# A change to a kernel

A Trainium2 kernel in raw Bass. Each change is traced through the code before it is run; then its result is given, and at the end why.

## The inputs

From the reference program:

~~~python
D_MODEL = 1024
BATCH = 1
SEQ = 512
DEPTH = 2
D_MIX = D_MODEL
W_CONV = D_MIX // 4
W_GLA = D_MIX // 4
W_MLA = D_MIX // 4
W_CFM = D_MIX // 4
SC_WIDTH = 3
GLA_HEADS = 4
GLA_DV = W_GLA // GLA_HEADS
GLA_DK = GLA_DV // 2
GLA_LOWRANK = 16
GLA_TAU = 16.0
GLA_CHUNK = 64
MLA_HEADS = 4
MLA_V_DIM = W_MLA // MLA_HEADS
MLA_NOPE = 64
MLA_ROPE = 32
MLA_Q_RANK = 256
MLA_KV_RANK = 128
ROPE_BASE = 10000.0
Q_BLOCK = 128
CFM_WIDTH = 31
D_FF = 2816
FFN_CONV_WIDTH = 3
DN_ALPHA = (2.0 * DEPTH) ** 0.25
DN_BETA = (8.0 * DEPTH) ** -0.25
EPS = 1e-5
SPLIT_SIZES = (
    W_CONV, W_CONV, W_CONV,
    GLA_HEADS * GLA_DK, GLA_HEADS * GLA_DK, W_GLA, W_GLA,
    GLA_LOWRANK, GLA_LOWRANK,
    MLA_Q_RANK, MLA_KV_RANK, MLA_ROPE,
    2 * W_CFM,
)
D_IN = sum(SPLIT_SIZES)
DEPTH_2 = 1
CTX_LEN = 256
GRID_W = 64
MIX_W = 2 * D_MODEL
SSD_HEADDIM = 64
SSD_W = 3 * MIX_W // 4
SSD_HEADS = SSD_W // SSD_HEADDIM
SSD_GROUPS = 4
SSD_HPG = SSD_HEADS // SSD_GROUPS
SSD_STATE = 128
def setup_inputs(seed=0):
    out = dict(first_inputs(seed))
    for name, value in second_inputs(seed + 1).items():
        if name != "x":
            out[name + "_2"] = value
    return out
def setup_inputs(seed=0):
    import zlib
    import numpy as np
    out = dict(_drawn_inputs(seed))
    spreads = {}
    factors = {'b_gla_a': 8.0,
     'g_gla_head': 6.704,
     'g_mla_q': 6.305,
     'g_mla_kv': 4.272,
     'g_cfm_ln': 5.17,
     'b_cfm_ln': 4.92,
     'g_branch': 3.417,
     'ctx_2': 7.158,
     'c_ctx_2': 8.0,
     'b_mod_2': 2.88,
     'norm1_w_2': 5.312,
     'norm2_w_2': 3.384,
     'conv_b_2': 21.996,
     'd_skip_2': 35.232,
     'ssd_norm_w_2': 6.205,
     'pool_scale_2': 2.799,
     'router_b_2': 6.975,
     'b1_2': 24.877,
     'b2_2': 64.0,
     'final_norm_w_2': 8.148}
    for name, (base, spread) in spreads.items():
        noise = np.random.default_rng([zlib.crc32(name.encode()), seed]).standard_normal(out[name].shape)
        drawn = base * np.exp(spread * noise) if base else spread * noise
        out[name] = jnp.asarray(drawn.astype(out[name].dtype))
    for name, factor in factors.items():
        out[name] = (out[name] * factor).astype(out[name].dtype)
    return out
~~~

## The kernel

This version passes the check below. Parts that the changes do not touch are left out, as marked.

~~~python
from contextlib import ExitStack
import numpy as np
import concourse.bass as bass
from concourse import mybir
P = 128
T = 512
TB = T // P
D = 1024
KD = D // P
DEPTH = 2
D_FF = 2816
KF = D_FF // P
HEADS = 4
# ... lines 14 to 23 left out
GRID_W = 64
GRID_ROWS = T // GRID_W
POOL_WINDOWS = (2, 4, 8, 16)
POOL_PAD = max(POOL_WINDOWS) // 2
# ... lines 28 to 32 left out
SSD_HEADS = GROUPS * HPG
HEAD_W = 64
SSD_W = SSD_HEADS * HEAD_W
GW = HPG * HEAD_W
XC = SSD_W // P
# ... lines 38 to 41 left out
SPLITS = 6
# ... lines 43 to 54 left out
RING = 8
TILE = 1024
TWO_PI = 2.0 * np.pi
WORK = 26016
# ... lines 59 to 74 left out
def offsets(spec, start=0):
    out, at = {}, start
# ... lines 77 to 86 left out
PROJ = ["a0", "a1", "gate0", "gate1", "misc", "ckv", "cq0", "cq1", "q", "k",
        "b0", "b1", "c0", "c1", "h0", "h1", "gg0", "gg1"]
SLOT = {n: i for i, n in enumerate(PROJ)}
# ... lines 90 to 93 left out
class Count:
    def __init__(self, key, found, prefix=()):
        self.key, self.found, self.prefix, self.n = key, found, prefix, 0
    def note(self, *name):
        self.found[self.prefix + name] = (self.key, self.n)
    def up(self, *names):
        self.n += 1
        for name in names:
            self.note(*name)
        return 1
# ... lines 104 to 107 left out
def build(nc, io, marks, found):
    with ExitStack() as ctx:
# ... lines 110 to 113 left out
        pe_done, act_done, dve_done = sem("pe_done"), sem("act_done"), sem("dve_done")
# ... lines 115 to 136 left out
        s_tile = [sem(f"weight_slot{r}_loaded") for r in range(RING)]
# ... lines 138 to 144 left out
        ring = sb("ring", [P, RING, TILE])
        hT = sb("hT", [P, KD, T])
        x_at = -(-nc.sbuf_base // 32) * 32
        xT = sb("xT", [P, KD, T])
# ... lines 149 to 160 left out
        work_at = -(-nc.sbuf_base // 32) * 32
# ... lines 162 to 165 left out
        def col(l, name, i=0):
            a = COMMON_AT[name][0] if l is None else at_ + l * LAYER_N + LAYER_AT[name][0]
            return cols[:, a + i:a + i + 1]
# ... lines 169 to 184 left out
        proj = rows(len(PROJ))
        vtok = rows(TB, MIX)
        mixer_start = place[0]
        kc = rows(HEADS)
        qc = rows(HEADS)
# ... lines 190 to 195 left out
        turned_at = place[0]
        turned = rows(2)
        place[0] = turned_at
        qdiag = region(2 * HEADS * T).rearrange("p (d j n) -> p d j n", d=2, j=TB)
        kdec = work[:, mixer_start + 10 * T:mixer_start + 14 * T].rearrange("p (d i s) -> p d i s", d=2, i=NSUB)
        amat23 = work[:, mixer_start + 14 * T:mixer_start + 22 * T].rearrange("p (h j t) -> p h j t", h=2, j=TB)
        place[0] = mixer_start
        dtmp = rows(2)
        khat = region(4 * P).rearrange("p (d r s) -> p d r s", d=2, r=2)
        qhat = region(4 * T).rearrange("p (d r t) -> p d r t", d=2, r=2)
        amat01 = sq[:].rearrange("p (h j) t -> p h j t", h=2)
# ... lines 207 to 212 stand in the diff
        place[0] = 0
        act_hi_ff, act_lo_ff = parts("act_hi_ff", ACT_SLOTS, T), parts("act_lo_ff", ACT_SLOTS, T)
        ubuf = rows(4, T + 2)
        cbuf = rows(4)
# ... lines 217 to 219 left out
        split_parts += [nc.alloc_sbuf_tensor_at(f"split_part{2 + i}", [P, TILE], F32R,
                                                offset=x_at + 4 * (KD * T + i * TILE))[:] for i in range(4)]
        split_hi, split_lo = split_parts[0::2], split_parts[1::2]
        y = xT
        mod_rows = rows(2)
        place[0] = 0
        xtok = rows(TB, SSD_W)
        btok = rows(TB, GROUPS * P)
        y_start = place[0]
        xctx = rows(CB, SSD_W)
# ... lines 230 to 232 left out
        states = rows(2, SSD_W)
        xw_at = place[0]
        xw, xs = region(SSD_W), region(SSD_W)
# ... lines 236 to 246 left out
        hc = work[:, seg_at:seg_at + KD * CTX].rearrange("p (k t) -> p k t", t=CTX)
        conv_x = xw[:, 0:2 * T].rearrange("p (r t) -> p r t", t=T)
        conv_c = xs[:, 0:2 * CTX].rearrange("p (r t) -> p r t", t=CTX)
        pad_x = padc[:].rearrange("p a t -> p (a t)")[:, 0:2 * (T + 4)].rearrange("p (r t) -> p r t", t=T + 4)
# ... lines 251 to 263 stand in the diff
        pool_s = states[:, 1, 0:2 * GRID_ROWS * 80].rearrange("p (r g t) -> p r g t", r=2, g=GRID_ROWS)
        pooled = work[:, xw_at + 2 * T:xw_at + 6 * T].rearrange("p (r t) -> p r t", t=T)
        pool_raw = [a[:].rearrange("p a t -> p (a t)")[:, i * T:(i + 1) * T] for a in (padc, pads) for i in range(2)]
        def squares(width):
# ... lines 268 to 279 left out
        w_parts = [nc.alloc_sbuf_tensor_at(f"w_part{i}", [P, TILE], F32R, offset=x_at + 4 * i * TILE)[:] for i in range(8)]
# ... lines 281 to 314 left out
        block = ctx.enter_context(nc.Block())
        def blocks_but_last(eng):
            return eng.value_load(table[0:1, 2, 0:1], min_val=EXPERTS - 1, max_val=MAX_BLOCKS - 1)
        def when(*name):
# ... lines 319 to 324 stand in the diff
        def own_turn(i, did):
            return i * per_turn(did.key) + (per_turn(did.key) + did.n)
        def per_turn(key):
            return marks[("per_turn", key)][1] if marks is not None else 64
        def tile_at(n):
            return marks[("tile", n)][1] if marks is not None else n
        def bank_of(*name):
            return banks[marks[("bank",) + name][1] if marks is not None else 0]
        @block.sync
        def _(sp):
            sp.dma_start(consts[:], io["consts"]).then_inc(s_const, 16)
            for i in range(4):
                sp.dma_start(xT[:, 2 * i:2 * i + 2, :],
# ... lines 338 to 342 left out
            for n in range(n_tiles):
                if n >= RING:
                    sp.wait_ge(s_used, n + 1 - RING)
                sp.dma_start(ring[:, n % RING, :], io["wstream"][tile_at(n)]).then_inc(s_tile[n % RING], 16)
                if n == RING + 1:
                    sp.wait_ge(dve_done, when("zeros"))
                    zeros = padc[:].rearrange("p a t -> p (a t)")[:, 0:D]
                    sp.dma_start(x_rows[T:, :].rearrange("(g p) d -> p g d", p=P),
                                 zeros.unsqueeze(1).to_broadcast([P, ROWS_X // P - TB, D])).then_inc(s_zero, 16)
            def load(e, t, signal, count):
# ... lines 353 to 358 left out
                sp.dma_start(ring[:, t % RING, :], src).then_inc(s_tile[t % RING], 16)
# ... lines 360 to 379 left out
            sp.wait_ge(dve_done, when("normed", ("final",), KD - 1))
            sp.dma_start(io["out"].rearrange("p (k t) -> p k t", t=T), xT[:]).then_inc(s_out, 16)
            sp.wait_ge(s_out, 16)
        @block.gpsimd
        def _(pool):
            pool.wait_ge(pe_done, when("full", "proj", 0, "cq1"))
            pool.dma_start(y_rows.rearrange("(g p) d -> p g d", p=P),
                           padc[:].rearrange("p a t -> p (a t)")[:, 0:D].unsqueeze(1).to_broadcast(
                               [P, ROWS_X // P, D])).then_inc(s_put, 16)
            did = Count("pool", found)
            for l in range(DEPTH):
                pool.wait_ge(dve_done, when("query", l, HEADS - 1))
                nc.gpsimd.memset(qdiag, 0.0).then_inc(pool_done, did.up(("qdiag_zero", l)))
            pool.wait_ge(pe_done, when("full", "up", DEPTH - 1, KF - 1, 1))
            pool.dma_start(hc, io["ctx"].rearrange("p (k t) -> p k t", t=CTX)).then_inc(s_ctx, 16)
            pool.wait_ge(act_done, when("norm_out", ("ln2", DEPTH - 1), KD - 1))
# ... lines 396 to 401 left out
            for half in range(2):
                for at, name, n in ((0, "b1", 2 * D), (2 * D, "b2", D)):
                    pool.dma_start(biases_raw[half * 32:half * 32 + 32, at:at + n], io[name]).then_inc(s_bias, 16)
# ... lines 405 to 485 left out
        def _(pe):
# ... lines 487 to 489 left out
            def bank(*name):
                if state["job"] % 8 == state["kept"]:
                    state["job"] += 1
                b = state["job"] % 8
                state["job"] += 1
                if holder[b] is not None:
                    pe.wait_ge(*reached("free", *holder[b]))
                holder[b] = name
                found[("bank",) + name] = ("bank", b)
                return banks[b]
            def mm(out, l, r, start, stop, *full):
                ins = nc.tensor.matmul(out, l, r, start=start, stop=stop)
                if full:
                    ins.then_inc(pe_done, did.up(("full",) + full))
                elif state["pending"]:
                    ins.then_inc(s_used, state["pending"])
                    state["pending"] = 0
# ... lines 507 to 512 left out
            def tile():
                if state["stream"] == MOD_AT:
                    state["stream"] += 6 * KD
                state["stream"] += 1
                return loaded(state["stream"] - 1)
            def modulation(c):
                out = bank("mod_rows", c)
                pe.wait_ge(act_done, when("csil"))
                first = state["tile"] % RING
                for j in range(4):
                    loaded(MOD_AT + 4 * c + j)
                whole = min(4, RING - first)
# ... lines 525 to 540 left out
            def used(n=1):
                state["pending"] += n
# ... lines 543 to 568 left out
            def running(kind, tag, src, k, ready):
                if k == 0:
                    state[kind] = bank(kind, tag)
                pe.wait_ge(*reached(*ready, k))
                mm(state[kind][:], ones_d, src[:, k, :], k == 0, k == KD - 1, *((kind, tag) if k == KD - 1 else ()))
# ... lines 574 to 592 left out
            for l in range(DEPTH):
# ... lines 594 to 611 left out
                pe.wait_ge(dve_done, when("normed", ("q", l), 1))
# ... lines 613 to 636 left out
                def latent_values(i):
# ... lines 638 to 640 left out
                    cols_of = slice(b * P, (b + 1) * P)
# ... lines 642 to 650 left out
                pe.wait_ge(act_done, when("key_nope", l, HEADS - 1))
# ... lines 652 to 668 left out
                pe.wait_ge(dve_done, when("norm_in", ("cfm", l)))
# ... lines 670 to 672 left out
                for j in range(TB):
# ... lines 674 to 686 left out
                    for h in range(HEADS):
                        out = bank("goff", l, j, h)
                        hp = slice(DK * h, DK * (h + 1))
                        if j > 0:
                            mm(out[:, 0:j * P], khat[hp, 1, j % 2, :], qhat[hp, 1, j % 2, 0:j * P], True, True,
                               *(("goff", l, j, h) if j == TB - 1 else ()))
                        if j < TB - 1:
                            mm(out[:, (j + 1) * P:T], khat[hp, 0, j % 2, :], qhat[hp, 0, j % 2, (j + 1) * P:T],
                               True, True, "goff", l, j, h)
                    if j == 0:
                        token_values(l, 2)
                    if j >= 2:
                        project(l, ("gg0", "gg1")[j - 2])
                pe.wait_ge(dve_done, when("amat", l))
                for pair in range(HEADS // 2):
# ... lines 702 to 729 stand in the diff
                def split_tile(t):
                    kind, a, b = FFN_SEQ[t]
                    found[("split", l, t)] = ("tile", state["tile"])
                    loaded(first + (2 * a + b if kind == "up" else 2 * KF + 3 * b + a))
                    pe.wait_ge(act_done, when("w_hi", l, t))
                    return split_hi[t % NSPLIT], split_lo[t % NSPLIT]
                def three(out, hi, lo, x_hi, x_lo, at, k, start, stop, *full):
                    w = slice(at * P, (at + 1) * P)
                    mm(out[:], hi[:, w], x_hi[:, k, :], start, False)
                    mm(out[:], lo[:, w], x_hi[:, k, :], False, False)
                    mm(out[:], hi[:, w], x_lo[:, k, :], False, stop, *full)
                def first_pair():
                    (hi0, lo0), (hi1, lo1) = split_tile(0), split_tile(1)
                    outs = [bank("up", l, 0, v) for v in range(2)]
                    for v, hi in enumerate((hi0, hi1)):
# ... lines 745 to 760 left out
                def up(t, c, v):
                    hi, lo = split_tile(t)
                    pe.wait_ge(dve_done, when("w_lo", l, t))
                    out = bank("up", l, c, v)
                    for k in range(KD):
                        three(out, hi, lo, h_hi, h_lo, k, k, k == 0, k == KD - 1,
                              *(("up", l, c, v) if k == KD - 1 else ()))
                    did.note("split_used", l, t)
                    used()
                def down(t, p, m):
                    hi, lo = split_tile(t)
# ... lines 772 to 929 left out
            def out2_products(half, outs, j, i):
# ... lines 931 to 935 left out
                hi, lo = (a[n % 3][:, j * P:(j + 1) * P] for a in (out2_hi, out2_lo))
# ... lines 937 to 1038 left out
            def expert_block(i, more):
# ... lines 1040 to 1045 left out
                def product(t, left_hi, left_lo, out, k):
                    pe.wait_ge(s_lo, i * MOE_TILES + (t + 1))
                    hi, lo = w_hi[t % SPLITS], w_lo[t % SPLITS]
# ... lines 1049 to 1112 left out
        def _(act):
            did = Count("act", found)
            norms = []
            def deviation(tag, eps="eps", width=T, scale=1.0, out=None):
                if out is None:
                    if len(norms) >= 2:
                        act.wait_ge(dve_done, when("normed_all", norms[-2]))
                    out = rstd[:, len(norms) % 2, 0:width]
                    norms.append(tag)
                nc.scalar.activation(probe[0:1, :], const("ones")[0:1, 0:1], ACT.Sqrt).then_inc(act_done, did.up())
                act.wait_ge(pe_done, when("full", "var", tag))
                act.wait_ge(act_done, did.n)
                nc.scalar.activation(out, bank_of("var", tag)[:, 0:width], ACT.Sqrt, bias=const(eps),
                    scale=scale).then_inc(act_done, did.up(("free", "var", tag), ("deviation", tag)))
# ... lines 1127 to 1149 left out
            for l in range(DEPTH):
# ... lines 1151 to 1179 left out
                def turned_out(i):
# ... lines 1181 to 1183 left out
                    nc.scalar.activation(probs_t[:, h % 2, :, b * P:(b + 1) * P], bank_of("turn", l,
                        i)[:].rearrange("p (s t) -> p s t", t=P), ACT.Copy).then_inc(act_done, did.up(("free",
                        "turn", l, i), ("turned", l, i)))
                def keep_latent(pair):
                    act.wait_ge(pe_done, when("full", "yc", l, pair))
                    act.wait_ge(act_done, did.n)
                    nc.scalar.activation(y[:, 4 + pair, :], bank_of("yc", l, pair)[:],
                        ACT.Copy).then_inc(act_done, did.up(("free", "yc", l, pair), ("yc", l, pair)))
                def keep_values(first):
                    for b in range(first, first + 2):
                        act.wait_ge(pe_done, when("full", "gv", l, b))
                        act.wait_ge(act_done, did.n)
                        nc.scalar.activation(vtok[:, b, :], bank_of("gv", l, b)[:, 0:MIX],
                            ACT.Copy).then_inc(act_done, did.up(("free", "gv", l, b), ("gv_kept", l, b)))
# ... lines 1198 to 1231 left out
                for j in range(TB):
# ... lines 1233 to 1236 left out
                    for d in range(2):
                        if 0 < (TB - 1 - j, j)[d]:
                            a = (j * P + P - 1, j * P)[d]
                            t0, t1 = (((j + 1) * P, T), (0, j * P))[d]
                            if j >= 2:
                                act.wait_ge(pe_done, when("full", "goff", l, j - 2, HEADS - 1))
# ... lines 1243 to 1253 left out
                    for h in range(HEADS):
                        act.wait_ge(pe_done, when("full", "goff", l, j, h))
                        src = bank_of("goff", l, j, h)
                        if j > 0:
                            act.wait_ge(act_done, did.n)
                            nc.scalar.activation(amat(h)[:, j, 0:j * P], src[:, 0:j * P],
                                ACT.Copy).then_inc(act_done, did.up(*([("free", "goff", l, j,
                                h)] if j == TB - 1 else [])))
                        if j < TB - 1:
                            act.wait_ge(act_done, did.n)
                            nc.scalar.activation(amat(h)[:, j, (j + 1) * P:T], src[:, (j + 1) * P:T],
                                ACT.Copy).then_inc(act_done, did.up(("free", "goff", l, j, h)))
                    if j == TB - 2:
                        keep("gg0")
                did.note("amat_off", l)
                nc.scalar.activation(proj[:, SLOT["gg0"], :], proj[:, SLOT["gg0"], :], ACT.Silu).then_inc(act_done,
                    did.up(("gate_gg0", l)))
                keep("gg1", ACT.Silu)
                shifted(("cfm", l), proj, y[:, 6:8, :], 2, lambda k: col(l, "cfm_b", k), ACT.Silu)
                def squared(tag, src, dst):
                    for k in range(2):
# ... lines 1275 to 1280 stand in the diff
                    nc.scalar.activation(proj[:, SLOT["b0"] + c, :], bank_of("yb", l, c)[:],
                        ACT.Copy).then_inc(act_done, did.up(("free", "yb", l, c)))
# ... lines 1283 to 1296 stand in the diff
                    act.wait_ge(s_tile[n % RING], 16 * (n // RING + 1))
                    act.wait_ge(pe_done, when("split_used", l, t - NSPLIT) if t >= NSPLIT else when("full", "var", ("ln1", l)))
                    nc.scalar.activation(split_hi[t % NSPLIT], ring[:, n % RING, :], ACT.Copy).then_inc(act_done,
                        did.up(("w_hi", l, t)))
                for t in range(NSPLIT):
                    round_tile_ff(t)
                for k in range(KD):
                    act.wait_ge(dve_done, when("normed", ("ln1", l), k))
                    nc.scalar.activation(h_hi[:, k, :], xT[:, k, :], ACT.Identity, bias=col(l, "ln1_b", k)).then_inc(
                        act_done, did.up(("h_hi", l, k)))
                shifted(("ln1", l), xT, hT, KD, lambda k: col(l, "ln1_b", k))
# ... lines 1308 to 1315 left out
                def round_act_ff(c):
                    act.wait_ge(dve_done, when("prod_ff", l, c))
                    nc.scalar.activation(act_hi_ff[:, c % ACT_SLOTS, :], gbuf[:, c % 2, :], ACT.Copy).then_inc(act_done,
                        did.up(("act_hi_ff", l, c)))
                def keep_mod_rows(c):
# ... lines 1321 to 1323 left out
                    nc.scalar.activation(mod_rows[:, c % 2, :], bank_of("mod_rows", c)[:], ACT.Copy).then_inc(act_done,
                        did.up(("mod_rows_kept", c), ("free", "mod_rows", c)))
                for t, (kind, c, v) in enumerate(FFN_SEQ):
# ... lines 1327 to 1348 left out
                    nc.scalar.activation(ubuf[:, i % 4, 1:T + 1], bank_of("up", l, c, v)[:],
                        ACT.Copy).then_inc(act_done, did.up(("free", "up", l, c, v), ("up_kept", l, c, v)))
# ... lines 1351 to 1358 left out
            for k in range(KD):
                act.wait_ge(dve_done, when("normed", ("ln2", DEPTH - 1), k))
                nc.scalar.activation(hT[:, k, :], xT[:, k, :], ACT.Identity, bias=col(DEPTH - 1, "ln2_b", k)).then_inc(
# ... lines 1362 to 1368 left out
            for part, at, width in (("x", 0, T), ("c", T, CTX)):
                act.wait_ge(pe_done, when("full", "dt_of", part))
                act.wait_ge(act_done, did.n)
                nc.scalar.activation(dt_t[:, at:at + width], bank_of("dt_of", part)[:, 0:width],
                    ACT.Copy).then_inc(act_done, did.up(("free", "dt_of", part), ("dt_kept",)))
# ... lines 1374 to 1384 left out
            def to_tokens(c):
                for kind, n, xd, bd in (("x", TB, xtok, btok), ("c", CB, xctx, bctx)):
# ... lines 1387 to 1389 left out
                    nc.scalar.activation(dst[:, :, o:o + P], bank_of("tok", kind, c)[:,
                        0:n * P].rearrange("p (b m) -> p b m", m=P), ACT.Copy).then_inc(act_done, did.up(("free",
# ... lines 1392 to 1487 left out
            def round_out2(n):
                half, i = divmod(n, MIXED)
                k, first = MIXED_ORDER[i], when("out2_tiles", half, i // 8)
# ... lines 1491 to 1610 left out
        def _(dve):
# ... lines 1612 to 1621 left out
            def inverse(tag, width=T, out=None):
                if out is None:
                    out = rstd[:, len(norms) % 2, 0:width]
                    norms.append(tag)
                dve.wait_ge(act_done, when("deviation", tag))
                nc.vector.reciprocal(out, out).then_inc(dve_done, did.up())
                dve.wait_ge(dve_done, did.n)
                return out
            def centre(tag, src, n):
                dve.wait_ge(pe_done, when("full", "mean", tag))
                mean = bank_of("mean", tag)
# ... lines 1633 to 1705 left out
            for l in range(DEPTH):
# ... lines 1707 to 1792 left out
                for i in range(HEADS * TB):
# ... lines 1794 to 1799 left out
                    if i == PADS_STEP:
                        for c in range(2):
                            dve.wait_ge(act_done, when("proj", l, f"c{c}"))
                            dve.wait_ge(act_done, when("proj", l, f"h{c}"))
                            dve.wait_ge(dve_done, did.n)
                            nc.vector.tensor_tensor(pads[:, c, 1:T + 1], proj[:, SLOT["c0"] + c, :],
                                proj[:, SLOT["h0"] + c, :], ALU.mult).then_inc(dve_done, did.up())
# ... lines 1807 to 1817 left out
                dve.wait_ge(act_done, when("proj", l, "b1"))
                for c in range(2):
                    dve.wait_ge(dve_done, did.n)
                    nc.vector.tensor_tensor(y[:, c, :], y[:, c, :], proj[:, SLOT["b0"] + c, :],
                        ALU.mult).then_inc(dve_done, did.up(("ya", l)))
                def key_args(j):
                    for d in range(2):
                        pos = cpos[:, d, j * P:(j + 1) * P]
                        anchor = pos.rearrange("p (i s) -> p i s", s=SUB)[:, :, (0, SUB - 1)[d]:(1, SUB)[d]]
                        if j == 0:
                            dve.wait_ge(pe_done, when("full", "turn", l, HEADS * TB - 1))
# ... lines 1829 to 1831 left out
                        nc.vector.tensor_tensor(kdec[:, d], pos.unsqueeze(1).to_broadcast([P, NSUB, P]),
                            anchor.to_broadcast([P, NSUB, P]), ALU.subtract).then_inc(dve_done,
                            did.up(("kdec_arg", l, j, d)))
                key_args(0)
                for j in range(TB):
# ... lines 1837 to 1843 left out
                    for d in range(2):
                        if 0 < (TB - 1 - j, j)[d]:
# ... lines 1846 to 1851 left out
                            nc.vector.tensor_tensor(qhat[:, d, j % 2, t0:t1], qhat[:, d, j % 2, t0:t1], proj[:,
                                SLOT["q"], t0:t1], ALU.mult).then_inc(dve_done, did.up(("qhat", l, j, d)))
                    if j == 0:
                        centre(("cfm", l), proj, 2)
                    if j in (1, 2):
                        dve.wait_ge(act_done, when("yc", l, HEADS // 2 - 1))
# ... lines 1858 to 1867 left out
                    for d, mask in enumerate((const("upto"), const("after"))):
                        dve.wait_ge(pe_done, when("full", "gdiag", l, j, d))
                        src = bank_of("gdiag", l, j, d)[:].rearrange("p (i h t) -> p h i t", h=HEADS, t=SUB)
                        m = mask.rearrange("p (i t) -> p i t", t=SUB).unsqueeze(1).to_broadcast([P, HEADS, NSUB, SUB])
                        dve.wait_ge(dve_done, did.n)
                        nc.vector.tensor_tensor(dtmp[:, d].rearrange("p (h i t) -> p h i t", h=HEADS, t=SUB), src, m,
                            ALU.mult).then_inc(dve_done, did.up(("free", "gdiag", l, j, d)))
                    dve.wait_ge(dve_done, did.n)
                    for g, am in enumerate((amat01, amat23)):
# ... lines 1877 to 1883 left out
                nc.vector.memset(negmax[:, 0:1], 0.0).then_inc(dve_done, did.up(("amat", l)))
                def branch(b, at=None):
                    dve.wait_ge(dve_done, did.n)
                    scaled(("branch", l, b), yn[:, 2 * b:2 * b + 2, :], y[:, 2 * b:2 * b + 2, :], 2,
# ... lines 1888 to 1912 stand in the diff
                dve.wait_ge(pe_done, when("full", "mix", l, KD - 1))
                nc.vector.memset(ubuf[:, :, 0:1], 0.0).then_inc(dve_done, did.up())
                nc.vector.memset(ubuf[:, :, T + 1:T + 2], 0.0).then_inc(dve_done, did.up(("pads_ff", l)))
                def rest_of_tile_ff(t):
                    n = when("split", l, t)
                    dve.wait_ge(act_done, when("w_hi", l, t))
                    nc.vector.tensor_tensor(split_lo[t % NSPLIT], ring[:, n % RING, :], split_hi[t % NSPLIT].bitcast(F32),
                        ALU.subtract).then_inc(dve_done, did.up(("w_lo", l, t)))
                for t in range(2):
                    rest_of_tile_ff(t)
                for k in range(KD):
                    dve.wait_ge(act_done, when("h_hi", l, k))
                    nc.vector.scalar_tensor_tensor(out=h_lo[:, k, :], in0=xT[:, k, :], scalar=col(l, "ln1_b", k),
                        in1=h_hi[:, k, :].bitcast(F32), op0=ALU.add, op1=ALU.subtract).then_inc(dve_done,
# ... lines 1927 to 1947 left out
                def rest_of_act_ff(c):
# ... lines 1949 to 1953 left out
                    nc.vector.tensor_tensor(act_lo_ff[:, c % ACT_SLOTS, :], gbuf[:, c % 2, :],
                        act_hi_ff[:, c % ACT_SLOTS, :].bitcast(F32), ALU.subtract).then_inc(dve_done,
                        did.up(("act_ff", l, c)))
                for t, (kind, a, b) in enumerate(FFN_SEQ):
# ... lines 1958 to 1983 left out
                    if a == 0:
                        dve.wait_ge(act_done, when("norm_out", ("ln1", l), b))
# ... lines 1986 to 1994 left out
            for k in range(KD // 2, KD):
                dve.wait_ge(act_done, when("norm_out", ("ln2", DEPTH - 1), k))
# ... lines 1997 to 2052 left out
            for s, (d, kind, b) in enumerate(SCAN):
# ... lines 2054 to 2130 left out
                first = s < 2
# ... lines 2132 to 2156 left out
            def pool_window(g):
# ... lines 2158 to 2161 left out
                lo, hi = POOL_PAD - window // 2 + 1, POOL_PAD + GRID_W + window // 2 - 1
# ... lines 2163 to 2166 left out
                while 2 * half < window:
                    lo, hi = lo + half, hi - half
# ... lines 2169 to 2187 left out
            def rest_of_out2(n):
                half, i = divmod(n, MIXED)
                k, first = MIXED_ORDER[i], when("out2_tiles", half, i // 8)
# ... lines 2191 to 2340 left out
            def rest_of_tile(i, t):
                dve.wait_ge(s_hi, i * MOE_TILES + (t + 1))
                nc.vector.tensor_tensor(w_lo[t % SPLITS], ring[:, t % RING, :], w_hi[t % SPLITS].bitcast(F32),
                                        ALU.subtract).then_inc(s_lo, 1)
            def rest_of_first_tile(t):
                dve.wait_ge(s_hi, t + 1)
                nc.vector.tensor_tensor(w_lo[t % SPLITS], ring[:, t % RING, :], w_hi[t % SPLITS].bitcast(F32),
                                        ALU.subtract).then_inc(s_lo, 1)
            for t in range(SPLITS // 2):
                rest_of_first_tile(t)
            for half in range(2):
                c = slice(4 * half, 4 * half + 4)
                dve.wait_ge(act_done, when("first_xg_hi", half))
                nc.vector.tensor_tensor(xg_lo[:, c, :], by_slot((6, 0)[half]), xg_hi[:, c, :].bitcast(F32),
                    ALU.subtract).then_inc(dve_done, did.up(("first_xg_kept",)))
            for t in range(SPLITS // 2, SPLITS):
                rest_of_first_tile(t)
            def expert_block(i, more):
# ... lines 2359 to 2373 left out
                def rest_of_act(half):
                    c = slice(4 * half, 4 * half + 4)
                    dve.wait_ge(moe_act_done, in_turn(i, "act_hi", half, more=more))
                    nc.vector.tensor_tensor(act_lo[:, c, :], by_slot(6 + half), act_hi[:, c, :].bitcast(F32),
                        ALU.subtract).then_inc(moe_dve_done, turn_did.up(("act_lo", half)))
# ... lines 2379 to 2391 left out
                if more:
                    for half in range(2):
                        c = slice(4 * half, 4 * half + 4)
                        dve.wait_ge(moe_act_done, in_turn(i, "xg_hi", half, more=more))
                        nc.vector.tensor_tensor(xg_lo[:, c, :], by_slot((6, 0)[half]), xg_hi[:, c, :].bitcast(F32),
                            ALU.subtract).then_inc(moe_dve_done, turn_did.up(("xg_kept", half)))
# ... lines 2398 to 2413 left out
            rms_scaled(("final",), xT, hT, lambda k: col2("final_w", k))
MIXED = XC + 4
MIXED_ORDER = list(range(XC, XC + 4)) + list(range(8, XC)) + list(range(8))
TURN_AHEAD = 2
PADS_LATE = 3
MOD_AT = DEPTH * (len(PROJ) + 4 + KD + 2 * KF + -(-KF // 8) * KD)
FFN_PARTS = -(-KF // 8)
FFN_SEQ = []
for _p in range(FFN_PARTS):
    _cs = range(8 * _p + (_p > 0), min(8 * _p + 9, KF))
    FFN_SEQ += [("up", _c, _v) for _c in _cs for _v in range(2)]
# ... lines 2425 to 2430 stand in the diff
    MOD_AT_SPOT["var", ("ln1", _l)] = _l * (len(MOD_BEHIND) + 1)
    MOD_TURNED_AT[_l, 3] = _l * (len(MOD_BEHIND) + 1)
    for _i, _t in enumerate(MOD_BEHIND):
        MOD_AT_SPOT[_l, _t] = _l * (len(MOD_BEHIND) + 1) + 1 + _i
        MOD_TURNED_AT[_l, _t + 3] = _l * (len(MOD_BEHIND) + 1) + 1 + _i
assert DEPTH * (len(MOD_BEHIND) + 1) == MOD_CHUNKS
# ... lines 2437 to 2464 left out
    full = -(-k // 8) * 8
# ... lines 2466 to 2470 left out
def layer_tiles(inp, l):
    w = inp["w_in"][l]
    zeros = lambda n: np.zeros((D, n), w.dtype)
    cut, at = {}, 0
# ... lines 2475 to 2488 left out
    up = np.zeros((P, 512), w.dtype)
# ... lines 2490 to 2521 left out
def layout(inputs):
# ... lines 2523 to 2534 left out
    tiles = sum((layer_tiles(inp, l) for l in range(DEPTH)), []) + block2_tiles(inp)
# ... lines 2536 to 2544 left out
def kernel(**inputs):
# ... lines 2546 to 2548 left out
    def program(marks):
# ... lines 2550 to 2553 left out
        found = {}
# ... lines 2555 to 2560 left out
~~~

## The check

Each version is built for the chip and then run in the instruction-level simulator with its race detector on. The run must end, and the outputs must be finite and agree with the reference within bounds. A version can fail by a data race, a semaphore race, a deadlock, NaN or inf, wrong values, a read of memory that it has not written, or a refusal by the build. The simulator fills memory that was never written with NaN and refuses most reads of bytes that still belong to an earlier tile. The race detector takes semaphore waits and drains, with what follows from them, as order. Queue order serves between TensorE's matmuls and transposes, except in the row-tile case below; on another engine it does not order a compute instruction's write after an earlier compute instruction's read, whatever the distance. It also counts as data races, when nothing orders them, two engines on one PSUM bank and 32-partition quadrant, reads included; two matmuls from different row tiles of one tiling mode into one bank and quadrant; and two Pool instructions in which different Q7 cores both read or both write the same 16 partitions, the cores being counted from each operand's start partition. A wait on an engine's compute instruction covers its earlier compute instructions. Most reads of SBUF or PSUM bytes last written under another tensor's name are refused, padding included.

## Change 1, to the kernel above

~~~diff
--- before.py
+++ after.py
@@ -207,6 +207,15 @@
         spare = lambda name: proj[:, SLOT[name]:SLOT[name] + 2, :]
         z_la, cneg, e_la, cpos = sq[:, 6:8, :], spare("misc"), spare("cq0"), spare("gate0")
         assert place[0] <= mixer_start + 7 * T
+        def rounded(name, at, n=T):
+            return nc.alloc_sbuf_tensor_at(name, [P, n], F32R, offset=work_at + 4 * at)[:]
+        yn_hi = [rounded(f"yn_hi{k}", turned_at + k * T) for k in range(KD)]
+        lo_at = {k: mixer_start + i * T for i, k in enumerate((0, 1, 4, 5))}
+        lo_at.update({k: mixer_start + (10 + i) * T for i, k in enumerate((6, 7, 2, 3))})
+        yn_lo = [rounded(f"yn_lo{k}", lo_at[k]) for k in range(KD)]
+        mix_at = (mixer_start + 4 * T, mixer_start + 14 * T, mixer_start + 17 * T)
+        mix_hi, mix_lo = ([rounded(f"mix_{('hi', 'lo')[o]}{i}", at + o * MIX_OPEN * P, MIX_OPEN * P)
+                           for i, at in enumerate(mix_at)] for o in range(2))
         deviations = work[:, mixer_start + 7 * T:mixer_start + 10 * T].rearrange("p (c t) -> p c t", t=T)
         early_squares = {"cfm": spare("cq0"), 0: spare("c0"), 2: spare("h0"), 3: spare("c0")}
         yn = proj[:, 0:KD, :]
@@ -251,13 +260,13 @@
         pad_c = pads[:].rearrange("p a t -> p (a t)")[:, 0:2 * (CTX + 4)].rearrange("p (r t) -> p r t", t=CTX + 4)
         zs = xw[:, 0:2 * T].rearrange("p (r t) -> p r t", t=T)
         sumsq = sb("sumsq", [P, TB])
-        def rounded(name, at):
+        def rounded_at(name, at):
             return nc.alloc_sbuf_tensor_at(name, [P, T], F32R, offset=at)[:]
-        mixed_hi = [rounded(f"mixed_hi{k}", work_at + 4 * k * T) for k in range(MIXED)]
-        lo_at = [at + 4 * i * T for at, n in ((work_at + 4 * (y_start + TB * SSD_W), 4), (work_at + 4 * (WORK - 6 * T), 6),
+        mixed_hi = [rounded_at(f"mixed_hi{k}", work_at + 4 * k * T) for k in range(MIXED)]
+        mixed_lo_at = [at + 4 * i * T for at, n in ((work_at + 4 * (y_start + TB * SSD_W), 4), (work_at + 4 * (WORK - 6 * T), 6),
                                               (padc_at, 2), (pads_at, 2), (x_at + 4 * 6 * T, 2)) for i in range(n)]
-        mixed_lo = [rounded(f"mixed_lo{k}", at) for k, at in enumerate(lo_at)]
-        out2_hi, out2_lo = ([rounded(f"out2_{('hi', 'lo')[o]}{i}", x_at + 4 * (2 * i + o) * T) for i in range(3)]
+        mixed_lo = [rounded_at(f"mixed_lo{k}", at) for k, at in enumerate(mixed_lo_at)]
+        out2_hi, out2_lo = ([rounded_at(f"out2_{('hi', 'lo')[o]}{i}", x_at + 4 * (2 * i + o) * T) for i in range(3)]
                             for o in range(2))
         dt_t = states[:, 0, 0:NB * P]
         pool_in = states[:, 0, 0:2 * GRID_ROWS * 80].rearrange("p (r g t) -> p r g t", r=2, g=GRID_ROWS)
@@ -319,6 +328,16 @@
             return marks[name][1] if marks is not None else 1
         def reached(*name):
             return (sems[marks[name][0]], marks[name][1]) if marks is not None else (pe_done, 1)
+        def mix_pieces(l, n):
+            if n < KD:
+                first = when("mix_tiles", l) % RING
+                whole, k = min(MIX_OPEN, RING - first), MIX_ORDER[n]
+                return [(slice(at * P, (at + c) * P), ring[:, slot:slot + c, k * P:(k + 1) * P])
+                        for at, slot, c in ((0, first, whole), (whole, 0, MIX_OPEN - whole)) if c]
+            m, half = divmod(n - KD, 2)
+            return [(slice(0, T), ring[:, (when("mix_tiles", l) + MIX_OPEN + m) % RING, half * T:(half + 1) * T])]
+        def mix_shape(a, n):
+            return a.rearrange("p (j m) -> p j m", m=P) if n < KD else a
         def in_turn(i, *name, more=True, back=0):
             key, count = marks[("moe" if more or back else "moe_last",) + name] if marks is not None else ("pe", 1)
             return i * per_turn(key) + (per_turn(key) * (1 - back) + count)
@@ -702,28 +721,54 @@
                     values(("yb", l, pair), vtok, lambda h, s: amat(h)[:, s, :], pair)
                 for c in range(2):
                     norm(("gla", l, c), sq, c, 1, const("heads64"), center=False)
-                def mix_part(w, out, m, ks):
-                    for k in ks:
-                        mm(out[:], w[:, k, :], yn[:, k, :], k == 0, k == 3, *(("mix", l, m) if k == 3 else ()))
-                opened = [(tile().rearrange("p (k m) -> p k m", m=P), bank("mix", l, m)) for m in range(MIX_OPEN)]
-                for b in (0, 2, 3):
-                    pe.wait_ge(dve_done, when("normed", ("branch", l, b), 1))
-                    for m, (w, out) in enumerate(opened):
-                        mix_part(w, out, m, (2 * b, 2 * b + 1))
-                    if b == 0:
+                def mix_three(n, out, at, k, start, stop, *full):
+                    w = slice(at * P, (at + 1) * P)
+                    mm(out[:], mix_hi[n % 3][:, w], yn_hi[k], start, False)
+                    mm(out[:], mix_lo[n % 3][:, w], yn_hi[k], False, False)
+                    mm(out[:], mix_hi[n % 3][:, w], yn_lo[k], False, stop, *full)
+                def mix_ready(n):
+                    pe.wait_ge(act_done, when("mix_hi", l, n))
+                    pe.wait_ge(dve_done, when("mix_lo", l, n))
+                    if n < KD:
+                        pe.wait_ge(act_done, when("yn_hi", l, MIX_ORDER[n]))
+                        pe.wait_ge(dve_done, when("yn_lo", l, MIX_ORDER[n]))
+                found[("mix_tiles", l)] = ("tile", state["tile"])
+                for m in range(MIX_OPEN):
+                    tile()
+                opened = [bank("mix", l, m) for m in range(MIX_OPEN)]
+                for n in range(KD - 2):
+                    mix_ready(n)
+                    for m, out in enumerate(opened):
+                        mix_three(n, out, m, MIX_ORDER[n], n == 0, False,
+                                  *(("mix_used", l, n) if m == MIX_OPEN - 1 else ()))
+                    did.note("mix_used", l, n)
+                    if n == 1:
                         variance(("branch", l, 3), early_squares[3])
-                    if b == 2:
+                    if n == 3:
                         variance(("branch", l, 1), sq[:, 2:4, :])
-                pe.wait_ge(dve_done, when("normed", ("branch", l, 1), 1))
-                for m in range(KD):
-                    if m < MIX_OPEN:
-                        mix_part(*opened[m], m, (2, 3))
-                    else:
-                        w = tile().rearrange("p (k m) -> p k m", m=P)
-                        mix_part(w, bank("mix", l, m), m, (0, 1, 4, 5, 6, 7, 2, 3))
-                    used()
-                    if m > 0:
-                        running("mean", ("ln1", l), xT, m - 1, ("norm_in", ("ln1", l)))
+                mix_ready(KD - 2)
+                mix_ready(KD - 1)
+                used(MIX_OPEN)
+                for m, out in enumerate(opened):
+                    mix_three(KD - 2, out, m, MIX_ORDER[KD - 2], False, False)
+                    mix_three(KD - 1, out, m, MIX_ORDER[KD - 1], False, True, "mix", l, m)
+                did.note("mix_used", l, KD - 2)
+                did.note("mix_used", l, KD - 1)
+                for m in range(MIX_OPEN, KD):
+                    tile()
+                    out = bank("mix", l, m)
+                    for half in range(2):
+                        n = KD + 2 * (m - MIX_OPEN) + half
+                        mix_ready(n)
+                        for k in range(4):
+                            mix_three(n, out, k, 4 * half + k, (half, k) == (0, 0), (half, k) == (1, 3),
+                                      *((("mix", l, m) if half else ("mix_used", l, n)) if k == 3 else ()))
+                        did.note("mix_used", l, n)
+                        if half:
+                            used()
+                        for k in range(2 * (n - KD), min(2 * (n - KD) + 2, MIX_OPEN)):
+                            running("mean", ("ln1", l), xT, k, ("norm_in", ("ln1", l)))
+                running("mean", ("ln1", l), xT, KD - 2, ("norm_in", ("ln1", l)))
                 running("mean", ("ln1", l), xT, KD - 1, ("norm_in", ("ln1", l)))
                 norm(("ln1", l), xT, 0, KD, ones_d)
                 first = state["stream"]
@@ -1275,6 +1320,24 @@
                         act.wait_ge(act_done, did.n)
                         nc.scalar.activation(dst[:, k, :], src[:, k, :], ACT.Square).then_inc(act_done,
                             did.up(("square", tag, k)))
+                def round_mix(n):
+                    tiles = when("mix_tiles", l)
+                    for j in range(MIX_OPEN) if n < KD else (MIX_OPEN + (n - KD) // 2,):
+                        act.wait_ge(s_tile[(tiles + j) % RING], 16 * ((tiles + j) // RING + 1))
+                    if n >= 3:
+                        act.wait_ge(pe_done, when("mix_used", l, n - 3))
+                    else:
+                        act.wait_ge(pe_done, when("full", "goff", l, TB - 1, HEADS - 1) if n == 0 else
+                                    when("full", "yb", l, HEADS // 2 - 1))
+                    for cols_of, src in mix_pieces(l, n):
+                        nc.scalar.activation(mix_shape(mix_hi[n % 3][:, cols_of], n), src, ACT.Copy).then_inc(act_done,
+                            did.up(("mix_hi", l, n)))
+                def round_yn(b):
+                    for k in (2 * b, 2 * b + 1):
+                        act.wait_ge(dve_done, when("normed", ("branch", l, b), k % 2))
+                        nc.scalar.activation(yn_hi[k], yn[:, k, :], ACT.Copy).then_inc(act_done, did.up(("yn_hi", l, k)))
+                round_mix(0)
+                round_yn(0)
                 for c in range(2):
                     act.wait_ge(pe_done, when("full", "yb", l, c))
                     act.wait_ge(act_done, did.n)
@@ -1283,14 +1346,24 @@
                     act.wait_ge(act_done, did.n)
                     nc.scalar.activation(sq[:, c, :], proj[:, SLOT["b0"] + c, :], ACT.Square).then_inc(act_done,
                         did.up(("square", ("gla", l, c), 0)))
+                round_yn(2)
+                for c in range(2):
+                    deviation(("gla", l, c))
+                round_mix(1)
+                round_mix(2)
                 act.wait_ge(pe_done, when("full", "var", ("branch", l, 0)))
                 squared(("branch", l, 3), y[:, 6:8, :], early_squares[3])
-                for c in range(2):
-                    deviation(("gla", l, c))
-                deviation(("branch", l, 3))
                 act.wait_ge(dve_done, when("yb_gated", l))
                 squared(("branch", l, 1), y[:, 2:4, :], sq[:, 2:4, :])
+                deviation(("branch", l, 3))
+                round_mix(3)
+                round_mix(4)
+                round_yn(3)
                 deviation(("branch", l, 1))
+                round_mix(5)
+                round_yn(1)
+                for n in range(6, MIX_UNITS):
+                    round_mix(n)
                 layer_norm(("ln1", l), xT, KD)
                 def round_tile_ff(t):
                     n = when("split", l, t)
@@ -1888,25 +1961,56 @@
                            lambda k: col(l, "branch_g", 2 * b + k), at)
                 scaled(("cfm", l), proj, proj, 2, lambda k: col(l, "cfm_g", k), deviations[:, 0, :])
                 dve.wait_ge(act_done, when("norm_out", ("cfm", l), 1))
-                branch(0, deviations[:, 1, :])
-                for c in range(2):
-                    o = proj[:, SLOT["b0"] + c, :]
-                    dve.wait_ge(dve_done, did.n)
-                    nc.vector.scalar_tensor_tensor(out=o, in0=o, scalar=col(l, "gla_head_g", c), in1=inverse(("gla",
-                        l, c)), op0=ALU.mult, op1=ALU.mult).then_inc(dve_done, did.up(("normed_all", ("gla", l, c))))
-                    dve.wait_ge(dve_done, did.n)
-                    dve.wait_ge(dve_done, did.n)
-                    nc.vector.tensor_tensor(y[:, 2 + c, :], o, proj[:, SLOT["gg0"] + c, :],
-                        ALU.mult).then_inc(dve_done, did.up(("yb_gated", l)))
-                branch(2, deviations[:, 2, :])
-                branch(3)
-                branch(1)
-                for m in range(KD):
+                def rest_of_mix(n):
+                    dve.wait_ge(act_done, when("mix_hi", l, n))
+                    for cols_of, src in mix_pieces(l, n):
+                        nc.vector.tensor_tensor(mix_shape(mix_lo[n % 3][:, cols_of], n), src,
+                            mix_shape(mix_hi[n % 3][:, cols_of].bitcast(F32), n), ALU.subtract).then_inc(dve_done,
+                            did.up(("mix_lo", l, n)))
+                def rest_of_yn(b):
+                    for k in (2 * b, 2 * b + 1):
+                        dve.wait_ge(act_done, when("yn_hi", l, k))
+                        nc.vector.tensor_tensor(yn_lo[k], yn[:, k, :], yn_hi[k].bitcast(F32), ALU.subtract).then_inc(
+                            dve_done, did.up(("yn_lo", l, k)))
+                def mixed_out(m):
                     dve.wait_ge(pe_done, when("full", "mix", l, m))
                     dve.wait_ge(dve_done, did.n)
                     nc.vector.scalar_tensor_tensor(out=xT[:, m, :], in0=hT[:, m, :], scalar=ALPHA, in1=bank_of("mix",
                         l, m)[:], op0=ALU.mult, op1=ALU.add).then_inc(dve_done, did.up(("free", "mix", l, m),
                         ("norm_in", ("ln1", l), m)))
+                branch(0, deviations[:, 1, :])
+                rest_of_mix(0)
+                branch(2, deviations[:, 2, :])
+                rest_of_yn(0)
+                rest_of_yn(2)
+                for c in range(2):
+                    o = proj[:, SLOT["b0"] + c, :]
+                    dve.wait_ge(dve_done, did.n)
+                    nc.vector.scalar_tensor_tensor(out=o, in0=o, scalar=col(l, "gla_head_g", c), in1=inverse(("gla",
+                        l, c)), op0=ALU.mult, op1=ALU.mult).then_inc(dve_done, did.up(("normed_all", ("gla", l, c))))
+                    dve.wait_ge(dve_done, did.n)
+                    dve.wait_ge(dve_done, did.n)
+                    nc.vector.tensor_tensor(y[:, 2 + c, :], o, proj[:, SLOT["gg0"] + c, :],
+                        ALU.mult).then_inc(dve_done, did.up(("yb_gated", l)))
+                rest_of_mix(1)
+                rest_of_mix(2)
+                branch(3)
+                rest_of_mix(3)
+                rest_of_mix(4)
+                rest_of_yn(3)
+                branch(1)
+                rest_of_mix(5)
+                rest_of_yn(1)
+                for n in (6, 7, 8):
+                    rest_of_mix(n)
+                for m in range(5):
+                    mixed_out(m)
+                rest_of_mix(9)
+                rest_of_mix(10)
+                mixed_out(5)
+                rest_of_mix(11)
+                for m in range(MIX_OPEN, KD):
+                    mixed_out(m)
                 dve.wait_ge(dve_done, did.n)
                 centre(("ln1", l), xT, KD)
                 scaled(("ln1", l), xT, xT, KD, lambda k: col(l, "ln1_g", k))
@@ -2425,6 +2529,8 @@
     FFN_SEQ += [("down", _p, _m) for _m in range(KD)]
 MOD_BEHIND = (7, 16, 25, 34, 43)
 MIX_OPEN = 6
+MIX_ORDER = (0, 1, 4, 5, 6, 7, 2, 3)
+MIX_UNITS = KD + 2 * (KD - MIX_OPEN)
 MOD_CHUNKS = 6 * D // T
 MOD_AT_SPOT, MOD_TURNED_AT = {}, {}
 for _l in range(DEPTH):
~~~

### Trace

1. The hunks, in diff order.
   - Setup A: F32R overlays on `work`. These are `yn_hi` (8 rows at `turned_at`), `yn_lo` (mixer rows 0-3 and 10-13) and `mix_hi`/`mix_lo` (three pairs at rows 4, 14, 17).
   - Setup B: the later `rounded` and `lo_at` become `rounded_at` and `mixed_lo_at`, with the same byte offsets.
   - Helpers: `mix_pieces` slices `ring`, and `mix_shape` reshapes.
   - PE: the fp32 mix products become three F32R products per block in 12 units. `mix_tiles`, `mix_used`, `used(6)` and the `running` calls change.
   - ACT: `round_mix` and `round_yn` are added, and the deviations and squares are reordered.
   - DVE: `rest_of_mix`, `rest_of_yn` and `mixed_out` are added, and `branch(2)` moves earlier.
   - Constants: `MIX_ORDER`, and `MIX_UNITS` = 8+2*2 = 12.

2. Space and overlap. `proj` is 18*512 = 9216 floats and `vtok` 4*256 = 1024, so `mixer_start` = 10240. `dtmp` is rows 0-1, `khat` row 2 (4*128 = 512), `qhat` rows 3-6, `deviations` 7-9, `kdec` 10-13, `amat23` 14-21. Each `mix` pair is 2*768 = 1536 floats = 3 rows: 4-6, 14-16, 17-19. `deviations` is untouched. `yn_hi` takes 8 rows, exactly the `region(2 * HEADS * T)` of `qdiag` from the same start. The lines fixing `turned_at` are left out, but `qdiag` already fits there. No two new live buffers share a row.

3. Who still uses the overlaid bytes?
   - `mix_hi[0]` lies on `qhat`. `round_mix(0)` waits for `full goff` of j=3, head 3, the last PE read.
   - `mix_hi[1]` and `mix_hi[2]` lie on `amat23`. Those rounds wait for `full yb` pair 1, its last reader.
   - `yn_hi` lies on `qdiag`. ACT waits for `normed` of branch 0, which DVE issues after its `gdiag` waits for j=3.
   - `yn_lo[0]` lies on `dtmp`, read by DVE itself, where queue order does not cover a write after a read. `rest_of_yn(0)` waits for `yn_hi` on ACT, which waited for a DVE instruction later than those reads. That closes it.
   - `yn_lo` on `khat` and `qhat[0]` follows the same ACT chain, which includes the goff wait.

4. Are the F32R bytes written under their own names before PE reads? Units 0-7 write 768 columns. For `first` = 5, `whole` = 3, giving slots 5,6,7 to columns 0:384 and slots 0,1,2 to 384:768. For `first` = 1 the second piece has c=0 and is dropped. Units 8-11 write and read 512 columns. `mix_ready(n)` waits for the last piece of hi and lo. All 16 `yn` parts are awaited during units 0-7. Unit 11 uses `yn_hi[4 + k]` with columns 4+k of the tile, so the indices agree.

5. Reuse of the three pairs. `round_mix(3)` waits for `mix_used` 0, put on the last product of m=5. DVE writes `mix_lo[0]` only after `mix_hi` 3, so it inherits that wait. Its earlier read of `mix_hi[0]` precedes `mix_lo` 0, which PE awaited. Units 6 and 7 are noted after `mix, l, 5`, so `round_mix(9)` and `round_mix(10)` wait past both. Unit 8 carries `mix_used` at k=3, and `round_mix(11)` waits for it.

6. Could a ring slot be refilled while ACT or DVE reads it? `used(MIX_OPEN)` follows `mix_ready(7)`, and the s_used increment of 6 rides on the next product without a `full` tag. Both readers of units 0-7 are awaited by then. Tile M+6 is released after `mix_ready(9)`, on running product k=2. Tile M+7 is released after `mix_ready(11)`, on running product k=6. ACT's `s_tile` waits all precede these releases, so no later increment can meet them.

7. Does the ring starve? Tile M+5 needs s_used >= M-2, M+6 needs M-1 and M+7 needs M. These count only tiles before M, whose last is gg1, and yb products without a tag follow. Six open tiles plus two fit RING = 8.

8. Cross-engine order.
   - ACT: mix 0, yn 0, yb copies, yn 2, gla deviations, mix 1-2, squares 3 and 1, deviation 3, mix 3-4, yn 3, deviation 1, mix 5, yn 1, mix 6-11.
   - DVE: branch 0, mix 0, branch 2, yn 0 and 2, gla, mix 1-2, branch 3, mix 3-4, yn 3, branch 1, mix 5, yn 1, mix 6-8, out 0-4, mix 9-10, out 5, mix 11, out 6-7.
   - PE's variance 3 after unit 1 needs square 3, issued after mix 2, whose only wait on PE is for yb. `yb_gated` needs gla deviations only. Mix 4 needs unit 1. Variance 1 after unit 3 precedes deviation 1.
   - Mix 9 needs units 6-7, and DVE reaches it after outs 0-4, which need only completed banks. No cycle appears.

9. Banks. Six opened banks j..j+5 and the two variances j+6, j+7 fill eight. Those last two reuse the gla variance banks, and both gla deviations now precede mix 1. `mix 6` needs `free mix 0` (`mixed_out(0)`). The mean bank needs out 1 and `mix 7` needs out 2. DVE reaches all three after `rest_of_mix(8)`, whose inputs do not depend on them. A kept bank would shift this; that state is left out.

10. Running means. Unit 8 gives k=0,1, unit 9 gives 2,3, unit 10 gives 4,5 and unit 11 gives none, then 6 and 7. Unit 10's k=5 needs `mixed_out(5)`, which sits before `rest_of_mix(11)` and so does not depend on unit 11. Each k occurs once.

11. Moved reads and rstd. Both engines keep the norm order gla0, gla1, branch 3, branch 1, so the two `rstd` slots match. `branch(2)` earlier writes misc/ckv over `cneg`; the `norm_out cfm` wait before it covers ACT's earlier reads. Square 3 reuses c0 after `full var` branch 0. Square 1 in `sq[2:4]` follows `yb_gated`.

12. After the mix, `ubuf` and the later FFN buffers may land on new overlays. DVE waits for `full mix` KD-1, which follows mix_lo 11, and ACT's first splits wait for `full var ln1`. Layer 1 memsets `qdiag` fully and rewrites `dtmp` and amat before reading.

13. Legality and numbers. Both matmul operands are F32R in SBUF, with 512 output columns in one bank. Hi*hi + lo*hi + hi*lo drops only lo*lo. Unit 0 alone starts the six groups, and the interleaved variances use other banks. `MIX_ORDER` covers 0-7 once.

14. Forecast: no fault was found. The riskiest new access is the ring refill against ACT and DVE reads, closed by `mix_ready(KD - 1)` before `used(MIX_OPEN)`. The remaining risk lies in left-out lines: the buffer layout and the kept bank.

Verdict before the run: it passes the check (chance of passing: 84 in 100).

### Result

The version failed with a data race.

~~~text
RaceCondition: Single-core race (core 0)
READ(mix_hi0_65) without proper synchronization with prior op WRITE(mix_hi0_65) which is Activation instruction #169, but this READ is only synchronized with Activation instructions through #168.
Prior Instruction I-11037 : ACT Activation out=[dt.float32r@mix_hi0_65_set+256:[[768, 128], [1, 512]]] in=[dt.float32@sb_ring_set:[[8192, 128], [1024, 4], [1, 128]], 0, 1, 0] func=ActivationFunctionType.Copy  update:S[act_done]++1
Current Instruction I-15010 : DVE TensorTensor out=[dt.float32r@mix_lo0_68_set+256:[[768, 128], [1, 512]]] in=[dt.float32@sb_ring_set:[[8192, 128], [1024, 4], [1, 128]], dt.float32@mix_hi0_65_set+256:[[768, 128], [1, 512]]] op=AluOpType.subtract  update:S[dve_done]++1
~~~

## Trying a fix

The message says DVE reads columns 256:768 of mix_hi0 while synchronized only through Activation #168; Activation #169 writes those columns. The reshaped source has four tiles, so this is the second piece of a wrapped unit: first = 6, whole = 2. Without marks, `when("mix_tiles", l)` returns 1, so `mix_pieces` gives one piece and `did.up` records one increment per unit. With marks the added `mix_pieces` gives two pieces, each incrementing `act_done`, while `when("mix_hi", l, n)` keeps the one-piece count and covers only the first. Later recorded counts likewise lag. `rest_of_mix` has the same slip on `dve_done` for `mix_lo`. A repair must make the recording pass and the using pass add the same number of increments. One increment on each unit's last piece does so on both engines, covers the earlier piece, and needs no particular order of tracing the blocks.

~~~diff
--- before.py
+++ after.py
@@ -1331,6 +1331,6 @@
                                     when("full", "yb", l, HEADS // 2 - 1))
                     for cols_of, src in mix_pieces(l, n):
-                        nc.scalar.activation(mix_shape(mix_hi[n % 3][:, cols_of], n), src, ACT.Copy).then_inc(act_done,
-                            did.up(("mix_hi", l, n)))
+                        ins = nc.scalar.activation(mix_shape(mix_hi[n % 3][:, cols_of], n), src, ACT.Copy)
+                    ins.then_inc(act_done, did.up(("mix_hi", l, n)))
                 def round_yn(b):
                     for k in (2 * b, 2 * b + 1):
@@ -1965,7 +1965,7 @@
                     dve.wait_ge(act_done, when("mix_hi", l, n))
                     for cols_of, src in mix_pieces(l, n):
-                        nc.vector.tensor_tensor(mix_shape(mix_lo[n % 3][:, cols_of], n), src,
-                            mix_shape(mix_hi[n % 3][:, cols_of].bitcast(F32), n), ALU.subtract).then_inc(dve_done,
-                            did.up(("mix_lo", l, n)))
+                        ins = nc.vector.tensor_tensor(mix_shape(mix_lo[n % 3][:, cols_of], n), src,
+                            mix_shape(mix_hi[n % 3][:, cols_of].bitcast(F32), n), ALU.subtract)
+                    ins.then_inc(dve_done, did.up(("mix_lo", l, n)))
                 def rest_of_yn(b):
                     for k in (2 * b, 2 * b + 1):
~~~

Each mix unit now adds exactly one to `act_done` and one to `dve_done`, however the ring wraps, so recorded counts match the traced instructions. A wait on the last piece also covers the uncounted first piece, for the readers and for reuse of the three pairs. No bytes or waits are added. The remaining risk is a second fault hidden by the early stop: bank reuse with the kept bank, or an overlay meeting a left-out buffer. Chance of passing: 80 in 100.

The patched version passed the check.

The run confirms that one increment per unit keeps recorded and emitted counts equal, and that a wait on a unit's last piece covers the earlier one; the patched version was not run on a chip. The patch cures the fault. It gives up only the first piece's own increment. The number of instructions still depends on `mix_tiles`, so the recorded counts match the increments, not the traced instructions as the try said. The hunks on the two engines were not tested apart.

## Why change 1 failed

A mark is valid only if, up to that mark, the pass that records it makes as many increments of its semaphore as the pass that uses it; this follows from `when` and `did.up`. Before the change no `mix_pieces` existed, and the mix products took whole tiles on PE.

A chip could meet the fault: the Trainium skill's architecture page says engines synchronise only through semaphores, and this one is awaited too low, so DVE may read columns that ACT has not yet written. The failing version was not run there.

The trace in hindsight. Step 4 is the false step. It said "`mix_ready(n)` waits for the last piece of hi and lo". It even tried `first` = 5 (two pieces) and `first` = 1 (one piece) without asking which start each pass sees. The real starts were never formed: 18 + 4 = 22 tiles before layer 0's mix give 22 % 8 = 6, and layer 1 starts at 144, with 144 % 8 = 0 and a single piece.

The sentence of step 4 that all 16 `yn` parts are awaited is false for the same reason. Steps 5 and 6 fail where they take ACT or DVE work as awaited. Step 3 fails where it takes the wait for `yn_hi` 0 as reaching `yn_hi`: in layer 0 it reaches only the second piece of unit 0, which ACT issued after its goff wait but before its wait for `normed` of branch 0. In layer 1 its wait for `normed` of branch 0 is too low as well. Steps 9, 11 and 12 fail where they rest, directly or through PE, on an ACT or DVE mark recorded after the first split unit of layer 0; the lag grows to eight after unit 7. PE's own counts, such as `mix_used`, and the issue orders in steps 8 and 10 do not depend on the number of pieces and stand. Step 14 is false too: it found no fault, took the ring refill as closed by `mix_ready(KD - 1)`, and put the remaining risk in left-out lines, while the fault lies in printed ones. The F32R overlay layout in step 2 stands unchanged in the patched version.

The kernel's `modulation` splits by `state["tile"] % RING`, PE's own count, which does not change between passes. Its `when("split", l, t)` only picks a slot and wait value.

To carry over. In a kernel that records semaphore counts in one pass and uses them in another, check that both passes make the same number of increments before each mark. Where a recorded mark decides a loop's trip count, work that count out with the placeholder value and with the real one.
